# A change to a kernel

A Trainium2 kernel in Tile. Each change is traced through the code before it is run; then its result is given, and at the end why.

## The inputs

From the reference program:

~~~python
D_MODEL = 1024
BATCH = 1
SEQ = 1024
DEPTH = 1
N_MEM = 256
D_MIX = D_MODEL
D_A = D_MIX // 4
D_B = D_MIX // 4
D_C = D_MIX // 2
H_A = 4
H_B = 4
H_C = 4
DH_A = D_A // H_A
DH_B = D_B // H_B
DH_C = D_C // H_C
CHUNK = 128
CONV_B = 31
CONV_C = 4
CONV_F = 3
N_XHEADS = 4
DH_X = D_MODEL // N_XHEADS
D_FF = ((8 * D_MODEL // 3 + 255) // 256) * 256
D_IN = 2 * D_A + 2 * D_B + 2 * D_C + 2 * H_C
RMS_EPS = 1e-6
LN_EPS = 1e-5
kernel_name = "hybrid_gmlp_conformer_mlstm_trunk"
_drawn_inputs = setup_inputs
def setup_inputs(seed: int = 0) -> dict:
    key = jax.random.key(seed)
    ks = iter(jax.random.split(key, 48))
    def nrm(shape, scale):
        return jax.random.normal(next(ks), shape, jnp.float32) * scale
    L = DEPTH
    return {
        "x": nrm((BATCH, SEQ, D_MODEL), 1.0),
        "mem": nrm((BATCH, N_MEM, D_MODEL), 1.0),
        "norm_mix_g": 1.0 + nrm((L, D_MODEL), 0.02),
        "w_in": nrm((L, D_MODEL, D_IN), D_MODEL ** -0.5),
        "b_igate": nrm((L, H_C), 0.1),
        "b_fgate": jax.random.uniform(next(ks), (L, H_C), jnp.float32, 3.0, 6.0),
        "ln_a_g": 1.0 + nrm((L, D_A), 0.02),
        "ln_a_b": nrm((L, D_A), 0.02),
        "w_s": nrm((L, H_A, CHUNK, CHUNK), CHUNK ** -0.5),
        "b_s": 1.0 + nrm((L, H_A, CHUNK), 0.1),
        "conv_b_w": nrm((L, CONV_B, D_B), CONV_B ** -0.5),
        "conv_b_b": nrm((L, D_B), 0.02),
        "gn_b_g": 1.0 + nrm((L, D_B), 0.02),
        "gn_b_b": nrm((L, D_B), 0.02),
        "conv_c_w": nrm((L, CONV_C, D_C), CONV_C ** -0.5),
        "conv_c_b": nrm((L, D_C), 0.02),
        "w_q_c": nrm((L, H_C, DH_C, DH_C), DH_C ** -0.5),
        "w_k_c": nrm((L, H_C, DH_C, DH_C), DH_C ** -0.5),
        "w_v_c": nrm((L, H_C, DH_C, DH_C), DH_C ** -0.5),
        "hn_c_g": 1.0 + nrm((L, D_C), 0.02),
        "skip_c": 1.0 + nrm((L, D_C), 0.02),
        "w_out": nrm((L, D_MIX, D_MODEL), D_MIX ** -0.5),
        "norm_x_g": 1.0 + nrm((L, D_MODEL), 0.02),
        "norm_mem_g": 1.0 + nrm((L, D_MODEL), 0.02),
        "w_xq": nrm((L, D_MODEL, D_MODEL), D_MODEL ** -0.5),
        "w_xkv": nrm((L, D_MODEL, 2 * D_MODEL), D_MODEL ** -0.5),
        "w_xo": nrm((L, D_MODEL, D_MODEL), D_MODEL ** -0.5),
        "norm_ffn_g": 1.0 + nrm((L, D_MODEL), 0.02),
        "w_up": nrm((L, D_MODEL, 2 * D_FF), D_MODEL ** -0.5),
        "conv_f_w": nrm((L, CONV_F, D_FF), CONV_F ** -0.5),
        "conv_f_b": nrm((L, D_FF), 0.02),
        "w_down": nrm((L, D_FF, D_MODEL), D_FF ** -0.5),
        "final_g": 1.0 + nrm((D_MODEL,), 0.02),
    }
def setup_inputs(seed=0):
    import zlib
    import numpy as np
    out = dict(_drawn_inputs(seed))
    spreads = {}
    factors = {'norm_mix_g': 2.946,
     'b_igate': 192.335,
     'ln_a_g': 8.0,
     'ln_a_b': 8.0,
     'conv_b_b': 5.063,
     'gn_b_g': 8.0,
     'gn_b_b': 8.0,
     'conv_c_b': 4.638,
     'hn_c_g': 8.0,
     'skip_c': 8.0,
     'norm_x_g': 8.0,
     'norm_mem_g': 8.0,
     'norm_ffn_g': 13.346,
     'conv_f_b': 16.62,
     'final_g': 20.624}
    for name, (base, spread) in spreads.items():
        noise = np.random.default_rng([zlib.crc32(name.encode()), seed]).standard_normal(out[name].shape)
        drawn = base * np.exp(spread * noise) if base else spread * noise
        out[name] = __import__('jax').numpy.asarray(drawn.astype(out[name].dtype))
    for name, factor in factors.items():
        out[name] = (out[name] * factor).astype(out[name].dtype)
    return out
~~~

## The kernel

This version passes the check below. Parts that the changes do not touch are left out, as marked.

~~~python
from contextlib import ExitStack
import concourse.bass as bass
from concourse import mybir
from concourse.masks import make_identity
F32 = mybir.dt.float32
F32R = mybir.dt.float32r
AF = mybir.ActivationFunctionType
ALU = mybir.AluOpType
AX = mybir.AxisListType
PSUM = bass.MemoryType.PSUM
P = 128
D = 1024
KT = D // P
S = 1024
TN = 512
WARM = 11
TB = 512
NB = S // TB
NM = 256
NCH = S // P
HC = 4
NXH = 4
FF = 2816
NFF = FF // P
NCK = 2
NST = 8 * NCK
EPS_RMS = 1e-6
EPS_LN = 1e-5
LATER = 400
T4, T2 = 6, 4
YA, YB, YH = 4, 2, 4
SEQ = [("v",), ("gates",), ("conv", 0), ("conv", 1), ("head", 0), ("head", 1), ("out", 0), ("norm", 0),
       ("head", 2), ("u", 0), ("out", 1), ("out", 2), ("u", 1), ("norm", 1), ("head", 3), ("out", 3)]
TILES = dict(conv=lambda j: [4 + j, 6 + j], v=lambda: [2, 3], head=lambda j: [8 + j], out=lambda j: [12 + j],
             u=lambda j: [j])
XLOAD = [2, 3, 5, 7, 8, 9, 10, 11]
C_MIX, C_X, C_MEM, C_FFN, C_FIN = 0, 8, 16, 24, 32
C_CBW = 40
C_GNG = C_CBW + 62
C_GNB = C_GNG + 2
C_CCW = C_GNB + 2
C_CCB = C_CCW + 16
C_HNG = C_CCB + 4
C_SKIP = C_HNG + 4
C_CBB = C_SKIP + 4
C_CFW = C_CBB + 2
C_CFB = C_CFW + 3 * NFF
C_GATE = C_CFB + NFF
C_LNG = C_GATE + 8
C_LNB = C_LNG + 2
C_BS = C_LNB + 2
C_BM = C_BS + 256
C_SG = C_BM + 8
C_SN = C_SG + 2
C_ALL = C_SN + 4
HALF0, HALF1 = C_CBW, C_CBB
class Stream:
    def __init__(self, nc, pool, srcs, ahead):
        self.nc, self.pool, self.srcs, self.ahead = nc, pool, srcs, ahead
        self.made, self.at = [], 0
        self.raws, self.nraw = pool, 2
    def _issue(self, between=()):
        i = len(self.made)
        nc = self.nc
        src = self.srcs[i]
        raw = self.raws.tile([P, 1056], F32, tag="raw", name=f"raw{i}", bufs=self.nraw)
        if self.small(src):
            both = self.side.tile([P, 2, 512], F32R, tag="side", name=f"w{i}", bufs=2)
            hi, lo = both[:, 0], both[:, 1]
        else:
            hi = self.pool.tile([P, 1088], F32R, tag="whi", name=f"whi{i}")
            lo = self.pool.tile([P, 1088], F32R, tag="wlo", name=f"wlo{i}")
# ... lines 73 to 78 left out
        for j, (s, part) in enumerate(parts):
# ... lines 80 to 90 left out
    def small(src):
        return len(src.shape) == 3
    def fill(self):
        while len(self.made) < len(self.srcs):
            if sum(not self.small(src) for src in self.srcs[self.at:len(self.made)]) > self.ahead:
                break
            self._issue()
    def next(self):
        self.fill()
        self.at += 1
        return self.made[self.at - 1]
def trunk(ctx, tc, a, outT, outN):
    nc = tc.nc
    mm = nc.tensor.matmul
    V, A, G = nc.vector, nc.scalar, nc.gpsimd
    const = ctx.enter_context(tc.tile_pool(name="const", bufs=1))
    const.tile([P, 24], F32, name="pad")
    big = ctx.enter_context(tc.tile_pool(name="big", bufs=6))
    wstack = ExitStack()
    wst = wstack.enter_context(tc.tile_pool(name="wst", bufs=3))
    mixc = ExitStack()
    mconst = mixc.enter_context(tc.tile_pool(name="mconst", bufs=1))
    pacc = ctx.enter_context(tc.tile_pool(name="pacc", bufs=4, space=PSUM))
    pms = ctx.enter_context(tc.tile_pool(name="pms", bufs=4, space=PSUM))
    dram = ctx.enter_context(tc.tile_pool(name="dram", bufs=1, space=bass.MemoryType.DRAM))
    def acc_ps(name):
        return pacc.tile([P, TB], F32, tag="acc", name=name)
    def ms_ps(name):
        return pms.tile([P, TB], F32, tag="ms", name=name)
    start = ExitStack()
    sp = start.enter_context(tc.tile_pool(name="start", bufs=1))
    cst = const.tile([P, C_ALL], F32, name="cst")
    nc.sync.dma_start(out=cst[:, 0:C_CBW], in_=a["cst"][:, 0:C_CBW])
    memT = sp.tile([P, KT, NM], F32, name="memT")
    msrc = a["memT"].rearrange("(k p) m -> p k m", p=P)
    nc.sync.dma_start(out=memT[:, 0:2], in_=msrc[:, 0:2])
    wsT = mconst.tile([P, 4, P], F32, name="wsT")
    def col(c):
        return cst[:, c:c + 1]
    kvd = dram.tile([16, P, NM], F32, name="kvd")
# ... lines 131 to 140 left out
    def splitg(hi, lo, src, g):
        A.activation(out=hi, in_=src, func=AF.Identity, scale=g)
        V.scalar_tensor_tensor(out=lo, in0=src, scalar=g, in1=hi.bitcast(F32), op0=ALU.mult, op1=ALU.subtract)
    def split(hi, lo, src):
        A.copy(out=hi, in_=src)
        V.tensor_tensor(out=lo, in0=src, in1=hi.bitcast(F32), op=ALU.subtract)
    mhl = (sp.tile([P, KT, NM], F32R, name="mhi"), sp.tile([P, KT, NM], F32R, name="mlo"))
    def split_mem(ks):
        for k in ks:
            splitg(mhl[0][:, k], mhl[1][:, k], memT[:, k], col(C_MEM + k))
    def load_mem(k):
        nc.sync.dma_start(out=memT[:, k:k + 2], in_=msrc[:, k:k + 2])
    st.raws, st.nraw = sp, 4
    ones = const.tile([P, P], F32, name="ones")
    V.memset(ones, 1.0)
    ps = ms_ps("warm")
    for i in range(WARM):
        mm(ps[:, 0:P], lhsT=ones, rhs=ones, start=True, stop=True)
    scr = sp.tile([P, 1], F32, name="scr")
    A.activation(out=scr, in_=ones[:, 0:1], func=AF.Identity)
    split_mem(range(0, 2))
    st._issue([lambda: (load_mem(2), split_mem([2, 3])), lambda: (load_mem(4), split_mem([4, 5]))])
# ... lines 163 to 166 left out
    ident = const.tile([P, P], F32, name="ident")
    make_identity(nc, ident)
    onesr = const.tile([P, P], F32R, name="onesr")
    V.tensor_copy(out=onesr, in_=ones)
    mhalf = const.tile([P, 32], F32, name="mhalf")
    V.memset(mhalf, -0.5)
    def mm3(ps, w, x, ws, xs, first, last):
        mm(ps, lhsT=ws(w[0]), rhs=xs(x[0]), start=first, stop=False)
        mm(ps, lhsT=ws(w[0]), rhs=xs(x[1]), start=False, stop=False)
        mm(ps, lhsT=ws(w[1]), rhs=xs(x[0]), start=False, stop=last)
    def gemm(ps, w, x, ks=range(KT)):
        ks = list(ks)
        for i, k in enumerate(ks):
            mm3(ps, w, x, lambda t: t[:, k * P:(k + 1) * P], lambda t: t[:, k, :], i == 0, i == len(ks) - 1)
    def rstd(dst, src, mul, eps, n, pool, t=None):
        t = pool.tile([P, 32], F32, tag="rstd", name="rstd", bufs=2) if t is None else t
        V.tensor_scalar(out=t[:, :n], in0=src, scalar1=mul, scalar2=eps, op0=ALU.mult, op1=ALU.add)
        G.tensor_tensor(out=dst, in0=t[:, :n], in1=mhalf[:, :n], op=ALU.pow)
    def sumsq(acc, src, first, pool, eng=G):
        if first:
            A.activation(out=acc, in_=src, func=AF.Square)
        else:
            n = acc.shape[-1]
            sq = pool.tile([P, TB], F32, tag="sq", name="sq", bufs=2)
            A.activation(out=sq[:, :n], in_=src, func=AF.Square)
            eng.tensor_tensor(out=acc, in0=acc, in1=sq[:, :n], op=ALU.add)
    def rms_tok(rs, accs, nt, pool, spare=None):
        ps = ms_ps("ssq")
        for t in range(nt):
            for i, acc in enumerate(accs):
                mm(ps[:, t:t + 1], lhsT=acc[:, t * P:(t + 1) * P], rhs=ones[:, 0:1], start=i == 0,
                   stop=i == len(accs) - 1)
        rstd(rs, ps[:, 0:nt], 1.0 / D, EPS_RMS, nt, pool, spare)
    def rms_bc(dst, rs, nt, pool, tag="sq", dpool=None):
        ps = ms_ps("rsb")
        dg = (dpool or pool).tile([P, 4, P], F32, tag=tag, name="dg", bufs=dict(sq=2, t=3, t2=T2, u=4)[tag])
        V.tensor_tensor(out=dg[:, 0:nt], in0=ident[:, None, :].to_broadcast([P, nt, P]),
                        in1=rs[:, 0:nt, None].to_broadcast([P, nt, P]), op=ALU.mult)
        mm(ps[:, :nt * P], lhsT=ones, rhs=dg[:, 0:nt, :].rearrange("p t c -> p (t c)"), start=True, stop=True)
        if dst is None:
            return ps[:, :nt * P]
        A.copy(out=dst, in_=ps[:, :nt * P])
    x = [big.tile([P, KT, TB], F32, tag="b16", name=f"x{b}") for b in range(NB)]
    xsrc = a["xT"].rearrange("(k p) t -> p k t", p=P)
    sqm = sp.tile([P, NM], F32, name="sqm")
    for k in range(KT):
        sumsq(sqm, memT[:, k], k == 0, sp)
    rsm = sp.tile([P, 2], F32, name="rsm")
    rsmb = sp.tile([P, NM], F32, name="rsmb")
    rs1 = const.tile([P, NCH], F32, name="rs1")
    rsb = const.tile([P, NB, TB], F32, name="rsb")
    hn = [(big.tile([P, KT, TB], F32R, tag="b16", name=f"h1hi{b}"),
           big.tile([P, KT, TB], F32R, tag="b16", name=f"h1lo{b}")) for b in range(NB)]
    sqx = [sp.tile([P, TB], F32, name=f"sqx{b}") for b in range(NB)]
    wait = []
    for n in range(16):
        w = st.next()
        if n in XLOAD:
# ... lines 225 to 230 left out
        if n < 8:
            ps = acc_ps("kv")
            gemm(ps[:, :NM], w, mhl)
            def put(n=n, ps=ps):
                kv = rsb[:, n // 2 % 2, n % 2 * NM:(n % 2 + 1) * NM]
                V.tensor_tensor(out=kv, in0=ps[:, :NM], in1=rsmb, op=ALU.mult)
                nc.scalar.dma_start(out=kvd[4 * (n // 2) + n % 2], in_=kv)
            wait.append(put)
        else:
            if n == 8:
                pv = [ms_ps("pv0"), ms_ps("pv1"), acc_ps("pv2"), acc_ps("pv3")]
            k = n - 8
            for i, ps in enumerate(pv):
                m, f = i // 2, i % 2
                mm3(ps, mhl, w, lambda t: t[:, k, m * P:(m + 1) * P], lambda t: t[:, f * TB:(f + 1) * TB],
                    k == 0, k == KT - 1)
        if n == 1:
            rms_tok(rsm, [sqm], 2, sp)
        if n == 2:
            rms_bc(rsmb, rsm, 2, sp)
        if n > 1:
            for f in wait:
                f()
            wait = []
        if n == 12:
            st.raws, st.nraw = wst, 2
        if n - 2 in XLOAD:
            k = XLOAD.index(n - 2)
            for b in range(NB):
                splitg(hn[b][0][:, k], hn[b][1][:, k], x[b][:, k], col(C_MIX + k))
                sumsq(sqx[b], x[b][:, k], k == 0, sp)
    for i, ps in enumerate(pv):
        m, f = i // 2, i % 2
        vs = rsb[:, f] if m == 0 else sp.tile([P, TB], F32, tag="sq", name="vs", bufs=2)
        A.activation(out=vs, in_=ps, func=AF.Identity, scale=rsm[:, m:m + 1])
        for j in range(2):
            nc.scalar.dma_start(out=kvd[4 * (2 * f + j) + 2 + m], in_=vs[:, j * NM:(j + 1) * NM])
    for b in range(NB):
        rms_tok(rs1[:, 4 * b:4 * b + 4], [sqx[b]], 4, sp)
    blk64 = mconst.tile([P, P], F32, name="blk64")
    V.memset(blk64, 0.0)
    V.memset(blk64[0:64, 0:64], 1.0 / 64)
    V.memset(blk64[64:128, 64:128], 1.0 / 64)
    bm = cst[0:32, C_BM:C_BM + 8]
    selg = mconst.tile([16, P], F32R, name="selg")
    for g in range(2):
        V.tensor_scalar(out=selg[:, 64 * g:64 * g + 64], in0=ones[0:16, 0:64], scalar1=cst[0:16, C_SG + g:C_SG + g + 1],
                        scalar2=None, op0=ALU.mult)
    seln = mconst.tile([64, 4, P], F32R, name="seln")
    for h in range(4):
        V.tensor_scalar(out=seln[:, h], in0=ones[0:64, :], scalar1=cst[0:64, C_SN + h:C_SN + h + 1], scalar2=None,
                        op0=ALU.mult)
    V.tensor_scalar(out=cst[:, HALF0:HALF1], in0=cst[:, HALF0:HALF1], scalar1=0.5, scalar2=None, op0=ALU.mult)
    start.close()
    mix = ExitStack()
    mp = mix.enter_context(tc.tile_pool(name="mix", bufs=2, reuse_waits="tile"))
    def t4(name, bufs=None):
        return mp.tile([P, 1040], F32, tag="t4", name=name, bufs=T4)
    def t2(name):
        return mp.tile([P, TB], F32, tag="t2", name=name, bufs=T2)
# ... lines 291 to 293 left out
    y = [big.tile([P, KT, TB], F32, tag="b16", name=f"y{b}") for b in range(NB)]
    def small(name, n, p=P, bufs=1):
        return mp.tile([p, n], F32, name=name, bufs=bufs)
    emt, atok, wg, dec = small("emt", 32), small("atok", 32), small("wg", 32), small("dec", 32)
    mb = small("mb", 64)
    Mb = mp.tile([64, NCH, P], F32R, name="Mb", bufs=1)
    def blockrows(dst, src):
        n = src.shape[0]
        V.tensor_tensor(out=dst, in0=src[:, None, :].to_broadcast([n, NCH, P]),
                        in1=bm[0:n, :, None].to_broadcast([n, NCH, P]), op=ALU.mult)
    gif = small("gif", 64)
    def gating():
        itok, ftok = gif[:, 0:32], gif[:, 32:64]
        lab, lmn, lf = small("lab", 32), small("lmn", 32), small("lf", 32)
        A.activation(out=lab, in_=ftok, func=AF.Abs)
        A.activation(out=lab, in_=lab, func=AF.Exp, scale=-1.0)
        A.activation(out=lab, in_=lab, func=AF.Ln, bias=ones[:, 0:1])
        V.tensor_scalar(out=lmn, in0=ftok, scalar1=0.0, scalar2=None, op0=ALU.min)
        V.tensor_tensor(out=lf, in0=lmn, in1=lab, op=ALU.subtract)
        yield
        ps = ms_ps("grow")
# ... lines 315 to 317 left out
        A.copy(out=grow, in_=ps[0:32, 0:256])
        gx = t2("gx")
        bc, ar, cm, Mr = (gx[0:32, i * P:(i + 1) * P] for i in range(4))
        V.tensor_tensor_scan(out=bc, data0=ones[0:32, :], data1=grow[:, P:], initial=0.0, op0=ALU.mult, op1=ALU.add)
        V.tensor_tensor(out=ar, in0=grow[:, 0:P], in1=bc, op=ALU.subtract)
        V.tensor_tensor_scan(out=cm, data0=ar, data1=ar, initial=-3.0e38, op0=ALU.max, op1=ALU.max)
        yield
        ps = ms_ps("r1")
# ... lines 326 to 328 left out
        A.copy(out=r1, in_=ps[0:1, 0:64])
# ... lines 330 to 339 left out
        ps = ms_ps("mb")
        mm(ps[:, 0:64], lhsT=ones[0:1, :], rhs=r2, start=True, stop=True)
        A.copy(out=mb, in_=ps[:, 0:64])
        ps = ms_ps("mc")
        mm(ps[0:32, 0:1], lhsT=r2[:, 0:32], rhs=ones[0:1, 0:1], start=True, stop=True)
        mcol = small("mcol", 1, 32)
        A.copy(out=mcol, in_=ps[0:32, 0:1])
# ... lines 347 to 349 left out
        ps = ms_ps("tk")
        nc.tensor.transpose(ps[:, 0:32], bc, ident[0:32, 0:32])
        nc.tensor.transpose(ps[:, 32:64], ar, ident[0:32, 0:32])
        A.activation(out=emt, in_=ps[:, 0:32], func=AF.Exp, scale=-1.0)
        A.copy(out=atok, in_=ps[:, 32:64])
        V.tensor_tensor(out=wg, in0=atok, in1=mb[:, 32:64], op=ALU.subtract)
        A.activation(out=wg, in_=wg, func=AF.Exp)
        V.tensor_tensor(out=dec, in0=mb[:, 0:32], in1=mb[:, 32:64], op=ALU.subtract)
        A.activation(out=dec, in_=dec, func=AF.Exp)
        Mh = mp.tile([32, P], F32R, tag="mhgh", name="Mh", bufs=1)
# ... lines 360 to 364 left out
    def flush():
        todo, deferred[:] = deferred[:], []
        for f in todo:
            f()
    def staged(gen):
        def step():
            try:
                next(gen)
            except StopIteration:
                return
            deferred.append(step)
        step()
    def ztile(evac):
        w = st.next()
        for b in range(NB):
            ps = acc_ps("z")
            gemm(ps, w, hn[b])
            evac(b, ps)
            flush()
    def scaled(dst, b, ps):
        V.tensor_tensor(out=dst, in0=ps, in1=rsb[:, b], op=ALU.mult)
    def silu2(dst, u, th):
        V.scalar_tensor_tensor(out=dst, in0=th, scalar=1.0, in1=u, op0=ALU.add, op1=ALU.mult)
    def head(j):
        r0 = 8 * j
        wqkv = mp.tile([P, 3, P], F32, tag="wqkv", name="wqkv", bufs=2)
# ... lines 391 to 393 left out
        def qk():
            ps = ms_ps("qk")
            mm(ps[:, 0:P], lhsT=wqkv[:, 0], rhs=wqkv[:, 1], start=True, stop=True)
            A.activation(out=wqkv[:, 0], in_=ps[:, 0:P], func=AF.Copy, scale=float(P) ** -0.5)
# ... lines 398 to 431 left out
        def oc_evac(b, ps):
            bs = slice(b * TB, (b + 1) * TB)
            scaled(oc[:, bs], b, ps)
            A.activation(out=oc[:, bs], in_=oc[:, bs], func=AF.Tanh, scale=0.5)
# ... lines 436 to 464 left out
        st6 = mp.tile([P, NCH, 6], F32, tag="st6", name="st6")
        mv = mp.tile([P, NCH, 2], F32, tag="mv", name="mv")
        C = None
        for g0, g1 in ((0, 3), (3, 6), (6, 8)):
# ... lines 469 to 475 left out
            for c in range(g0, g1):
# ... lines 477 to 479 left out
                if c < NCH - 1:
                    Cn = mp.tile([P, 129], F32, tag="C", name="C", bufs=3)
# ... lines 482 to 486 left out
                    C = Cn
# ... lines 488 to 492 left out
    def head_out(j, oc, oc_evac, num3, mv):
        r0 = 8 * j
        ztile(oc_evac)
        dm = mp.tile([P, NCH], F32, tag="dm", name="dm")
# ... lines 497 to 500 left out
        vr = mp.tile([P, NCH], F32, tag="vr", name="vr")
        V.tensor_tensor(out=vr, in0=mv[:, :, 1], in1=dm, op=ALU.mult)
        V.tensor_tensor(out=vr, in0=vr, in1=dm, op=ALU.mult)
        rr = mp.tile([P, NCH], F32, tag="rr", name="rr")
        rstd(rr, vr, 1.0, EPS_LN, NCH, mp)
        V.tensor_tensor(out=rr, in0=rr, in1=dm, op=ALU.mult)
        mr = mp.tile([P, NCH], F32, tag="mr", name="mr")
# ... lines 508 to 511 left out
        def finish_head():
            for _ in range(YH):
                yield
            for b in range(NB):
                ps = ms_ps("hT")
                for c in range(4):
                    nc.tensor.transpose(ps[:, c * P:(c + 1) * P], num3[:, 4 * b + c, 0:P], ident)
                yj = y[b][:, 4 + j]
                A.activation(out=yj, in_=yj, func=AF.Copy, scale=col(C_SKIP + j))
                V.scalar_tensor_tensor(out=yj, in0=ps, scalar=col(C_HNG + j), in1=yj, op0=ALU.mult, op1=ALU.add)
                V.scalar_tensor_tensor(out=yj, in0=oc[:, b * TB:(b + 1) * TB], scalar=1.0, in1=yj,
                                       op0=ALU.add, op1=ALU.mult)
        staged(finish_head())
    gv = mp.tile([P, 2, NCH], F32, name="gv", bufs=1)
    gr = small("gr", 16)
    grT = small("grT", P, 16)
    geo = mp.tile([P, 2, 16], F32, name="geo", bufs=1)
# ... lines 529 to 532 left out
    def cb(name):
        return mp.tile([P, 1056], F32, tag="cb", name=name, bufs=4)
    def pairs(v):
        return v.rearrange("p (m e) -> p m e", e=2)
    def conv_b(j):
        at = cb("a")
        yp = cb("yp")
        X = [yp[:, 0:528], yp[:, 528:1056]]
# ... lines 541 to 543 left out
        def g_evac(b, ps):
            th = t2("gth")
            scaled(th, b, ps)
            A.activation(out=th, in_=th, func=AF.Tanh, scale=0.5)
            silu2(yp.rearrange("p (e m) -> p m e", e=2)[:, 15 + b * 256:15 + (b + 1) * 256],
                  pairs(at[:, b * TB:(b + 1) * TB]), pairs(th))
# ... lines 550 to 554 left out
        u = [pairs(y[b][:, 2 + j]) for b in range(NB)]
        def taps(dst, src, ws, first=None):
            for i, wk in enumerate(ws):
                if i == 0 and first is None:
                    V.tensor_scalar(out=dst, in0=src[:, 0:TB], scalar1=wk, scalar2=None, op0=ALU.mult)
                else:
                    V.scalar_tensor_tensor(out=dst, in0=src[:, i:i + TB], scalar=wk, in1=dst, op0=ALU.mult,
                                           op1=ALU.subtract if i == 0 else ALU.add)
        with tc.high_priority(offset=-LATER):
# ... lines 564 to 576 left out
    def conv_b_out(j):
        def mean(b):
            u = y[b][:, 2 + j]
            ps = ms_ps("gnm")
            mm(ps, lhsT=blk64, rhs=u, start=True, stop=True)
            V.tensor_tensor(out=u, in0=u, in1=ps, op=ALU.subtract)
            sq = mp.tile([P, TB], F32, tag="tb", name="gsq", bufs=1)
            A.activation(out=sq, in_=u, func=AF.Square)
            return sq
        def var(b, sq):
            ps = ms_ps("gnv")
            for c in range(4):
                mm(ps[:, 2 * c:2 * c + 2], lhsT=sq[:, c * P:(c + 1) * P], rhs=blk64[:, 0:P:64], start=True, stop=True)
            V.tensor_copy(out=gv[:, :, 4 * b:4 * b + 4], in_=ps[:, 0:8].rearrange("p (c g) -> p g c", g=2))
        def finish_b():
# ... lines 592 to 601 left out
            gh = mp.tile([32, P], F32R, tag="mhgh", name="gh", bufs=1)[0:16]
# ... lines 603 to 605 left out
            for src in (gh.bitcast(F32), grT):
                g = mp.tile([P, 1040], F32R, tag="t4", name="Gb", bufs=T4)[0:16, 0:S]
# ... lines 608 to 611 left out
            for b in range(NB):
# ... lines 613 to 618 left out
                th = mp.tile([P, TB], F32, tag="tb", name="bth", bufs=1)
# ... lines 620 to 623 left out
    def gmlp():
        vt = [t4("vt0"), t4("vt1")]
        vt4 = [v[:, 0:1024].rearrange("p (c d) -> p c d", c=4) for v in vt]
        st6 = mp.tile([P, NCH, 6], F32, tag="st6", name="st6")
        mv = mp.tile([P, NCH, 2], F32, tag="mv", name="mv")
        wv2 = [st.next() for _ in range(2)]
        def bcast():
            yield
            for b in range(NB):
                rms_bc(rsb[:, b], rs1[:, 4 * b:4 * b + 4], 4, mp, "t2")
                yield
# ... lines 635 to 651 left out
        rv = mp.tile([P, NCH], F32, tag="rr", name="rv")
# ... lines 653 to 656 left out
        bs2 = mp.tile([P, 2, P], F32, name="bs2", bufs=1)
        ps = ms_ps("ws")
# ... lines 659 to 664 left out
        def spatial(b):
            for j in range(2):
                ps = ms_ps("sT")
                for c in range(4):
                    for i in range(2):
                        h = 2 * j + i
                        mm(ps[64 * i:64 * i + 64, c * P:(c + 1) * P], lhsT=vt4[b][:, c, 64 * h:64 * h + 64],
                           rhs=wsT[:, h], start=True, stop=True)
                V.scalar_tensor_tensor(out=y[b][:, j].rearrange("p (c t) -> p c t", c=4),
                                       in0=ps.rearrange("p (c t) -> p c t", c=4),
                                       scalar=col(C_LNG + j), in1=bs2[:, None, j].to_broadcast([P, 4, P]),
                                       op0=ALU.mult, op1=ALU.add)
        def finish_a():
            for _ in range(YA):
                yield
            for b in range(NB):
                spatial(b)
                yield
        staged(finish_a())
    def gmlp_out(j, b, ps):
        t = t2("gl")
        scaled(t, b, ps)
        A.activation(out=t, in_=t, func=AF.Gelu)
        V.tensor_tensor(out=y[b][:, j], in0=t, in1=y[b][:, j], op=ALU.mult)
    made = {}
    def make_head(j):
        made[j] = head(j)
# ... lines 692 to 700 left out
    ap = att.enter_context(tc.tile_pool(name="att", bufs=2, reuse_waits="tile"))
    st.side = ap
    def new_hl(name, b):
        return (big.tile([P, KT, TB], F32R, tag="b16", name=f"{name}hi{b}"),
                big.tile([P, KT, TB], F32R, tag="b16", name=f"{name}lo{b}"))
    def resid(b, n, ps, s=slice(0, TB)):
        V.tensor_tensor(out=h[b][:, n, s], in0=h[b][:, n, s], in1=ps, op=ALU.add)
    korder = [6, 1, 0, 2, 4, 5, 7, 3]
    rs2 = const.tile([P, NCH], F32, name="rs2")
    rsn = const.tile([P, NCH], F32, name="rsn")
    yhl, h, h2 = [], [], []
    def split_y(b, i):
        k = korder[i]
        split(yhl[b][0][:, k], yhl[b][1][:, k], y[b][:, k])
    def split_h(b, n):
        splitg(h2[b][0][:, n], h2[b][1][:, n], h[b][:, n], col(C_X + n))
    def q_part(b, d, wq, q):
        ps = acc_ps("q")
        gemm(ps, wq[d], h2[b])
        t = ap.tile([P, 2, TB], F32R, tag="q", name="q", bufs=6)
        split(t[:, 0], t[:, 1], ps)
        q[b].append((t[:, 0], t[:, 1]))
# ... lines 723 to 725 left out
    def load_h(b, n):
        nc.sync.dma_start(out=h[b][:, n], in_=xsrc[:, n, b * TB:(b + 1) * TB])
    h.append(big.tile([P, KT, TB], F32, tag="b16", name="h0"))
    yhl.append(new_hl("y", 1))
    def scales2(b, sqa):
        bs = slice(4 * b, 4 * b + 4)
        rms_tok(rs2[:, bs], [sqa], 4, ap)
        V.tensor_scalar(out=rsn[:, bs], in0=rs2[:, bs], scalar1=-1.0 / 16, scalar2=None, op0=ALU.mult)
        V.tensor_scalar(out=rs2[:, bs], in0=rs2[:, bs], scalar1=1.0 / 16, scalar2=None, op0=ALU.mult)
    sq2 = [rsb[:, b] for b in range(NB)]
    for b in range(NB):
# ... lines 737 to 753 left out
        if b == 0:
            h.append(big.tile([P, KT, TB], F32, tag="b16", name="h1"))
    for n in range(KT):
        split_h(1, n)
    ORDER = ["P1", "P6", "P5", "P7", "P2", "P4", "P3"]
    pending = []
    def catch_up():
        todo, pending[:] = pending[:], []
        for f in todo:
            f()
    def scores(b, q, kT):
        pT = (ap.tile([P, 2, TB], F32R, tag="phi", name="phi"), ap.tile([P, 2, TB], F32R, tag="plo", name="plo"))
        pt = []
        for t2 in range(2):
# ... lines 768 to 776 left out
            mx = ap.tile([P, 2], F32, tag="mx", name="mx")
            V.tensor_reduce(out=mx, in_=ps3, axis=AX.X, op=ALU.max)
            V.tensor_tensor(out=mx, in0=mx, in1=rsn[:, 4 * b + 2 * t2:4 * b + 2 * t2 + 2], op=ALU.mult)
            pr = ap.tile([P, 2, NM], F32, tag="pr", name="pr")
            sm = ap.tile([P, 2], F32, tag="sm", name="sm")
# ... lines 782 to 788 left out
            def turn(t2=t2, pr=pr):
                if t2 == 0:
                    pt.extend([ms_ps("pt0"), ms_ps("pt1")])
                for i in range(2):
                    for m in range(2):
                        t = 2 * t2 + i
                        nc.tensor.transpose(pt[m][:, t * P:(t + 1) * P], pr[:, i, m * P:(m + 1) * P], ident)
                if t2 == 1:
                    for m in range(2):
                        split(pT[0][:, m], pT[1][:, m], pt[m])
            pending.append(turn)
        return pT
    def att_out(b, Bt, pT, last=None, hook=None):
        for n in range(KT):
            if n == 4:
                catch_up()
            if n == 2 and hook is not None:
                hook()
            ps = acc_ps("ao")
            for m in range(2):
                mm3(ps, Bt, pT[m], lambda t: t[:, m, n * P:(n + 1) * P], lambda t: t, m == 0, m == 1)
            resid(b, n, ps)
            if last is not None:
                last(n)
    NSH = NXH - 1
    od = {p: dram.tile([P, NSH, TB], F32, name=f"od{p}") for p in ORDER}
    o3d = dram.tile([P, 2, TB], F32, name="o3d")
    def o_tile(name, n=4):
        return ap.tile([P, TB], F32, tag=f"o{n}", name=name, bufs=n)
    def o_part(hd, b, v, pT, o):
        for d in range(2):
# ... lines 820 to 822 left out
            if hd == NSH and b == 0:
                t = ap.tile([P, 2, TB], F32R, tag="q", name="o3", bufs=6)
# ... lines 825 to 834 left out
        def put(p, t):
            (nc.sync if hd == NSH - 1 else nc.gpsimd).dma_start(out=od[p][:, hd], in_=t)
# ... lines 837 to 859 left out
    for n in range(NSH - 1):
# ... lines 861 to 864 left out
        for b in range(NB):
            q_part(0, b, w, nq)
            pT.append(scores(b, q[b], kT))
        for b in range(NB):
            q_part(1, b, w, nq)
# ... lines 870 to 876 left out
    for b in range(NB):
        q_part(0, b, w, nq)
        pT.append(scores(b, q[b], kT))
    o_part(NSH - 1, 0, v, pT[0], o)
    kT = st.next()
# ... lines 882 to 884 left out
    w3 = big.tile([P, 2, 2, D], F32R, tag="b16", name="w3")
    for d in range(2):
        raw = wst.tile([P, 1056], F32, tag="raw", name="w3r", bufs=2)
# ... lines 888 to 893 left out
    o_part(NSH, 0, v, p3[0], o)
    p3.append(scores(1, nq[1], kT))
    att_out(0, (w3[:, 0], w3[:, 1]), [(o[d, 0][:, 0], o[d, 0][:, 1]) for d in range(2)])
    os_at = tc.cur_priority
    o_part(NSH, 1, v, p3[1], o)
    hd = [[dram.tile([P, TB], F32, name=f"hd{b}{n}") for n in range(KT)] for b in range(NB)]
    sq3 = [[rsb[:, b]] for b in range(NB)]
    rs3 = const.tile([P, NCH], F32, name="rs3")
    def scales3(b, pool, tag):
        bs = slice(4 * b, 4 * b + 4)
        rms_tok(rs3[:, bs], sq3[b], 4, pool)
        pending.append(lambda: rms_bc(rsb[:, b], rs3[:, bs], 4, pool, tag))
    def keep(b, new_tile, lone):
        done = []
        def last(n):
            nc.sync.dma_start(out=hd[b][n], in_=h[b][:, n])
            sq = new_tile() if done else sq3[b][0]
            A.activation(out=sq, in_=h[b][:, n], func=AF.Square)
            if len(done) >= KT - lone:
                sq3[b].append(sq)
            elif done:
                G.tensor_tensor(out=sq3[b][0], in0=sq3[b][0], in1=sq, op=ALU.add)
            done.append(n)
        return last
    att.close()
    wstack.close()
    fo = ExitStack()
    fp = {tag: fo.enter_context(tc.tile_pool(name=f"f{tag}", bufs=2, reuse_waits="tile"))
          for tag in ("w2", "s", "raw", "u")}
    fp["w1"] = fp["u"]
    fx = {p: fo.enter_context(tc.tile_pool(name=f"fx{p}", bufs=1, reuse_waits="tile")) for p in ("P4", "P3", "P2")}
    rs4 = const.tile([P, 4], F32, name="rs4")
    HB = TB
    W2 = dict(P1=("A", 0), P2=("A", 1), P6=("S", 0), P5=("S", 1), P7=("R", 0), P3=("R", 1), P4=("Z", 0))
    BANK = dict(P1="X", P2="X", P6="Y", P7="Y", P4="Y", P5="Z", P3="Z")
    def op_tile(name, extra=False):
        t = (opx if extra else big).tile([P, 2, 4, HB], F32R, tag="x16" if extra else "b16", name=name)
        return t[:, 0], t[:, 1]
    def fill_op(op, src, k0=0, k1=4):
        A.copy(out=op[0][:, k0:k1], in_=src)
        V.tensor_tensor(out=op[1][:, k0:k1], in0=src, in1=op[0][:, k0:k1].bitcast(F32), op=ALU.subtract)
    class Unit:
        def __init__(self, pool, name, load, take, nk=4, nraw=3):
            self.pool, self.name, self.load, self.take = pool, name, load, take
            self.width, self.nraw = nk * P, nraw
            self.w, self.ps, self.u3 = {}, {}, None
        def tile(self, tag, bufs, n, dt=F32):
            return self.pool[tag].tile([P, n, self.width] if dt == F32 else [P, 2, n, self.width], dt, tag=tag,
                                  name=f"{tag}{self.name}", bufs=bufs)
        def fetch(self):
            self.raw = [self.tile("raw", self.nraw, 2) for i in range(2)]
            for i in range(2):
                self.load(i, self.raw[i])
        def part(self, key, src, n, t=None):
            t = t or self.tile(f"w{n}", 4 if n == 2 else 1, n, F32R)
            A.copy(out=t[:, 0], in_=src)
            V.tensor_tensor(out=t[:, 1], in0=src, in1=t[:, 0].bitcast(F32), op=ALU.subtract)
            self.w[key] = t
        def prep_a(self):
            self.part("A", self.raw[0], 2)
        def prep_s(self):
            r, v = self.raw
            s = self.tile("s", 1 if self.nraw == 2 else 2, 2)
            V.tensor_tensor(out=s[:, 1], in0=v[:, 0], in1=v[:, 1], op=ALU.add)
            V.tensor_tensor(out=s[:, 0], in0=s[:, 1], in1=r[:, 0], op=ALU.subtract)
            self.part("S", s, 2)
            self.s = s
        def prep_r(self):
            r, v = self.raw
            s = r if self.nraw == 2 else self.tile("s", 2, 2)
            V.tensor_tensor(out=s[:, 0], in0=r[:, 0], in1=v[:, 0], op=ALU.subtract)
            V.tensor_tensor(out=s[:, 1], in0=r[:, 1], in1=self.s[:, 0], op=ALU.subtract)
            self.part("R", s, 2)
        def prep_z(self):
            self.part("Z", self.raw[1][:, 1:2], 1)
        def prod(self, p, op):
            bank = BANK[p]
            first = p in ("P1", "P6", "P5")
            if first:
                self.ps[bank] = ms_ps(f"{bank}{self.name}") if bank == "Z" else acc_ps(f"{bank}{self.name}")
            ps = self.ps[bank]
            key, i = W2[p]
            w = self.w[key][:, :, i]
            n = op[0].shape[1]
            for k in range(n):
                for j, (wi, xi) in enumerate(((0, 0), (0, 1), (1, 0))):
                    mm(ps, lhsT=w[:, wi, k * P:(k + 1) * P], rhs=op[xi][:, k], start=first and k == 0 and j == 0,
                       stop=k == n - 1 and j == 2, skip_group_check=True)
            self.take(self, p)
    UB = [6]
    def u_tile(name):
        return fp["u"].tile([P, HB], F32, tag="u", name=name, bufs=UB[0])
    def sums(u, p, c11, c12, c21, c22):
        ps = u.ps[BANK[p]]
# ... lines 988 to 1003 left out
    def part_in(hi, lo, src):
        nc.sync.dma_start(out=lo.bitcast(F32), in_=src)
        def part():
            A.copy(out=hi, in_=lo.bitcast(F32))
            V.tensor_tensor(out=lo, in0=lo.bitcast(F32), in1=hi.bitcast(F32), op=ALU.subtract)
        return part
    loaded = []
    def behind(n):
        while len(loaded) > n:
            loaded.pop(0)()
    def run(u, nxt, ops, hooks={}, order=ORDER):
# ... lines 1015 to 1029 left out
        def load(i, raw):
            nc.sync.dma_start(out=raw.rearrange("p a b -> p (a b)"), in_=a["w_ox"][j + 4 * i])
        def add(b, n, x):
            V.tensor_tensor(out=h[b][:, n], in0=h[b][:, n], in1=x, op=ALU.add)
# ... lines 1034 to 1061 left out
    keep0 = keep(0, lambda: u_tile("sq"), 2)
    ounits = [ox_unit(j) for j in range(4)]
    with tc.high_priority(offset=tc.cur_priority - ox_at):
        ounits[0].fetch()
        ounits[0].prep_a()
    with tc.high_priority(offset=tc.cur_priority - os_at):
# ... lines 1068 to 1070 left out
    OX = ("P1", "P6", "P5", "P7", "P4", "P2", "P3")
    for i, p in enumerate(OX):
        pool, tag = (fx[p], "x") if p in fx else (big, "b16")
        t = pool.tile([P, 2, NSH, HB], F32R, tag=tag, name=f"o{p}")
# ... lines 1075 to 1084 left out
    def get_o3():
        t = big.tile([P, 2, 2, TB], F32R, tag="b16", name="o3")
        loaded.append(part_in(t[:, 0], t[:, 1], o3d))
        lastw["o"] = [(t[:, 0, d], t[:, 1, d]) for d in range(2)]
    def get_w3():
        t = big.tile([P, 2, 2, D], F32R, tag="b16", name="w3")
        for d in range(2):
            for c in (slice(0, HB), slice(HB, D)):
                raw = u_tile("w3r")
                nc.sync.dma_start(out=raw, in_=a["w_xo"][d][:, c])
                loaded.append(lambda d=d, c=c, raw=raw: split(t[:, 0, d, c], t[:, 1, d, c], raw))
        lastw["w"] = t[:, 0], t[:, 1]
    run(ounits[3], None, ops, dict(P1=get_o3, P6=get_w3, P7=lambda: behind(4), P2=lambda: behind(2),
                                   P4=lambda: behind(0)), ("P1", "P6", "P7", "P2", "P4"))
    rms_tok(rs3[:, 0:4], sq3[0], 4, None, u_tile("rstd"))
    norm_at = tc.cur_priority
    for p in ("P5", "P3"):
# ... lines 1102 to 1106 left out
    opx = ffn.enter_context(tc.tile_pool(name="opx", bufs=1, reuse_waits="tile"))
    ffn.enter_context(tc.tile_pool(name="rpad", bufs=1, side="right")).tile([P, 56], F32, name="rpad")
    fp = {tag: ffn.enter_context(tc.tile_pool(name=f"g{tag}", bufs=2, reuse_waits="tile", side=side))
          for tag, side in (("raw", "right"), ("w2", "right"), ("u", "left"))}
    fp["s"] = fp["w1"] = fp["u"]
    ups = ExitStack()
    up = ups.enter_context(tc.tile_pool(name="up", bufs=2, reuse_waits="tile"))
    gp = up.tile([P, 2 + S], F32, name="gp", bufs=1)
    G.memset(gp[:, 0:2], 0.0)
    gd = [{p: dram.tile([P, 4, HB], F32, name=f"gd{c}{p}") for p in ORDER} for c in range(NCK)]
    gr = [dram.tile([P, S], F32, name=f"gr{f}") for f in range(NST, NFF)]
    gate = {}
    def glu(f):
        cv = up.tile([P, S], F32, tag="cv", name="cv")
        A.activation(out=cv, in_=gp[:, 0:S], func=AF.Identity, scale=col(C_CFW + 3 * f), bias=col(C_CFB + f))
# ... lines 1122 to 1124 left out
        A.activation(out=cv, in_=cv, func=AF.Gelu)
# ... lines 1126 to 1130 left out
        if f % 2 == 1:
# ... lines 1132 to 1134 left out
            def put(p, t):
                nc.sync.dma_start(out=gd[c][p][:, m], in_=t)
            def t_tile(name):
                return up.tile([P, HB], F32, tag="t", name=name, bufs=3)
# ... lines 1139 to 1152 left out
    def up_unit(f):
        def load(i, raw):
            nc.sync.dma_start(out=raw.rearrange("p a b -> p (a b)"), in_=a["w_up"][f + i * NFF])
        def val():
            if f not in gate:
                gate[f] = up.tile([P, S], F32, tag="val", name="val", bufs=1)
            return gate[f]
        def take(u, p):
            sums(u, p, lambda: gp[:, 2:2 + HB], lambda: gp[:, 2 + HB:2 + S], lambda: val()[:, 0:HB],
                 lambda: val()[:, HB:S])
            if p == "P3":
                glu(f)
        return Unit(fp, f"u{f}", load, take)
    units = [up_unit(f) for f in range(NFF)]
    def norm(b, n):
        V.scalar_tensor_tensor(out=h[b][:, n], in0=h[b][:, n], scalar=col(C_FFN + n), in1=rsb[:, b],
                               op0=ALU.mult, op1=ALU.mult)
    def tsub(out, x, y):
        V.tensor_tensor(out=out, in0=x, in1=y, op=ALU.subtract)
    def fill(op, src, halves=((0, 2), (2, 4))):
        for k0, k1 in halves:
            fill_op(op, src[:, k0:k1], k0, k1)
    u0, u1 = units[0:2]
    with tc.high_priority(offset=tc.cur_priority - glu_at):
        for u in (u0, u1):
            u.fetch()
    first = u1.tile("w2", 4, 2, F32R)
    with tc.high_priority(offset=tc.cur_priority - part_at):
        u0.part("A", u0.raw[0], 2)
        u0.part("V", u0.raw[1], 2)
    def plain(u, key, kb, op, ps):
        w = u.w[key][:, :, kb]
        for k in range(4):
            for j, (wi, xi) in enumerate(((0, 0), (0, 1), (1, 0))):
                mm(ps, lhsT=w[:, wi, k * P:(k + 1) * P], rhs=op[xi][:, k], start=kb == 0 and k == 0 and j == 0,
                   stop=kb == 1 and k == 3 and j == 2)
    def pair(u, kb, op, pss):
        for key, ps in zip("AV", pss):
            plain(u, key, kb, op, ps)
    def banks(u):
        return [acc_ps(f"{key}{u.name}") for key in "AV"]
    def scale0():
        with tc.high_priority(offset=tc.cur_priority - norm_at):
            rms_bc(rsb[:, 0], rs3[:, 0:4], 4, up, "u", fp["u"])
    ops = {}
    att_out(1, lastw["w"], lastw["o"], keep(1, lambda: up.tile([P, HB], F32, tag="t", name="sq", bufs=3), 3), scale0)
    ops["P1"], ops["P2"] = op_tile("oB11"), op_tile("oB21")
    for q, p in ((0, "P1"), (4, "P2")):
        with tc.high_priority(offset=tc.cur_priority - norm_at if q == 0 else 0):
            for k in range(0, 4, 2):
                for n in (q + k, q + k + 1):
                    norm(0, n)
                fill_op(ops[p], h[0][:, q + k:q + k + 2], k, k + 2)
    u1.part("A", u1.raw[0], 2, first)
    u1.part("V", u1.raw[1], 2)
    c0 = [ms_ps(f"{key}u0") for key in "AV"]
    plain(u0, "A", 0, ops["P1"], c0[0])
    scales3(1, up, "t")
# ... lines 1211 to 1214 left out
    val0 = up.tile([P, S], F32, tag="val", name="val", bufs=1)
    A.copy(out=gp[:, 2:2 + HB], in_=c0[0])
    A.copy(out=val0[:, 0:HB], in_=c0[1])
    B12, ops["P3"] = op_tile("oB12"), op_tile("oB22")
    for q, op in ((0, B12), (4, ops["P3"])):
        for k in range(0, 4, 2):
            for n in (q + k, q + k + 1):
                norm(1, n)
            fill_op(op, h[1][:, q + k:q + k + 2], k, k + 2)
    c1 = banks(u1)
    pair(u1, 0, ops["P1"], c1)
    pair(u1, 1, ops["P2"], c1)
    held = [up.tile([P, HB], F32, tag="t", name="held", bufs=3) for _ in range(2)]
    for t, ps in zip(held, c1):
        A.copy(out=t, in_=ps)
    units[2].fetch()
    d0, d1 = banks(u0), banks(u1)
    pair(u0, 0, B12, d0)
    for k in (0, 2):
        tsub(h[0][:, k:k + 2], h[1][:, k:k + 2], h[0][:, k:k + 2])
    ops["P5"] = op_tile("oT1", True)
    fill(ops["P5"], h[0][:, 0:4])
    for k in (0, 2):
# ... lines 1238 to 1240 left out
    t4s = [u_tile("t4") for _ in range(4)]
    for k, t in enumerate(t4s):
        tsub(t, h[0][:, 4 + k], h[1][:, 4 + k])
    pair(u1, 0, B12, d1)
    ops["P6"] = op_tile("oT2")
    fill(ops["P6"], h[1][:, 4:8])
    pair(u0, 1, ops["P3"], d0)
    A.copy(out=gp[:, 2 + HB:2 + S], in_=d0[0])
    A.copy(out=val0[:, HB:S], in_=d0[1])
    units[2].prep_s()
    ops["P7"] = op_tile("oT3")
    fill(ops["P7"], h[1][:, 0:4])
    pair(u1, 1, ops["P3"], d1)
    gate[0] = val0
    glu(0)
    ops["P4"] = op_tile("oT4")
    for k, t in enumerate(t4s):
        fill_op(ops["P4"], t[:, None], k, k + 1)
    A.copy(out=gp[:, 2:2 + HB], in_=held[0])
    A.copy(out=gp[:, 2 + HB:2 + S], in_=d1[0])
    val1 = up.tile([P, S], F32, tag="val", name="val", bufs=1)
    A.copy(out=val1[:, 0:HB], in_=held[1])
    A.copy(out=val1[:, HB:S], in_=d1[1])
# ... lines 1264 to 1267 left out
    def down_unit(c, j):
        def load(i, raw):
            nc.sync.dma_start(out=raw.rearrange("p a b -> p (a b)"), in_=a["w_dn"][c, j + 4 * i])
        def take(u, p):
            made = {}
            def out(b, n):
                def f():
                    made[b, n] = dn.tile([P, HB], F32, tag="c", name="c", bufs=3)
                    return made[b, n]
                return f
            sums(u, p, out(0, j), out(1, j), out(0, j + 4), out(1, j + 4))
            for (b, n), t in made.items():
                G.dma_start(out=hd[b][n], in_=t, accum_op=ALU.add)
        return Unit(fp, f"d{c}{j}", load, take)
    dunits = [down_unit(c, j) for c in range(NCK) for j in range(4)]
    def refill(c, new):
        def hook(p):
            def f():
                new[p] = op_tile(f"g{c}{p}", p == "P6")
                loaded.append(part_in(*new[p], gd[c][p]))
                behind(2)
            return f
        return {p: hook(p) for p in ORDER}
# ... lines 1291 to 1296 left out
    fw = fin.enter_context(tc.tile_pool(name="fw", bufs=2, reuse_waits="tile"))
    dns = ExitStack()
    dn = dns.enter_context(tc.tile_pool(name="dn", bufs=2, reuse_waits="tile"))
    ws, gts, wraw = [], [], []
    NR = NFF - NST
    def w_in_last():
        raw = fp["raw"].tile([P, 2, HB], F32, tag="raw", name="rw", bufs=3)
        w1 = raw.rearrange("p a b -> p (a b)")
        i = len(wraw)
        nc.sync.dma_start(out=w1, in_=a["w_down"][NST + i])
        wraw.append(w1)
    def w_part():
        i = len(ws)
        t = (fw if i < 2 else fp["w2"]).tile([P, 2, 2, HB], F32R, tag="w2", name="wf", bufs=2 if i < 2 else 4)
        w = t.rearrange("p a b c -> p a (b c)")
        A.copy(out=w[:, 0], in_=wraw[i])
        V.tensor_tensor(out=w[:, 1], in0=wraw[i], in1=w[:, 0].bitcast(F32), op=ALU.subtract)
        ws.append((w[:, 0], w[:, 1]))
    def g_in_last(n=1):
        gt = big.tile([P, 2, 2, S], F32R, tag="b16", name="gt")
        for i in range(2):
            loaded.append(part_in(gt[:, 0, i], gt[:, 1, i], gr[2 * len(gts) + i]))
        gts.append((gt[:, 0], gt[:, 1]))
# ... lines 1320 to 1331 left out
    fe = fin.enter_context(tc.tile_pool(name="fin", bufs=2, reuse_waits="tile"))
    h = [big.tile([P, KT, TB], F32, tag="b16", name=f"hf{b}") for b in range(NB)]
# ... lines 1334 to 1337 left out
    def take_up():
        todo, later[:] = later[:], []
        for f in todo:
            f()
    def finish(sqa):
        rms_tok(rs4, [sqa], 4, fe)
        o = big.tile([P, KT, TB], F32, tag="b16", name="o")
        def write():
            ps = rms_bc(None, rs4, 4, fe)
            for n in range(KT):
                V.scalar_tensor_tensor(out=o[:, n], in0=h[0][:, n], scalar=col(C_FIN + n), in1=ps,
                                       op0=ALU.mult, op1=ALU.mult)
                nc.sync.dma_start(out=outT[n * P:(n + 1) * P], in_=o[:, n])
        later.append(write)
    sqa = fe.tile([P, TB], F32, name="sqf", bufs=1)
# ... lines 1353 to 1362 left out
    gfin = fp["raw"].tile([P, 2, HB], F32, tag="raw", name="gfin", bufs=3).rearrange("p a b -> p (a b)")
    nc.sync.dma_start(out=gfin, in_=a["gfin"])
    ht = opx.tile([P, 4, D], F32, tag="x16", name="ht")
# ... lines 1366 to 1372 left out
    for i in range(4):
        t = TB + i * P
        ss = fe.tile([P, 5], F32, tag="ss", name="ss")
# ... lines 1376 to 1391 left out
        A.activation(out=h0, in_=h0, func=AF.Copy, scale=ss[:, 4:5])
# ... lines 1393 to 1401 left out
    def cols(v):
        return v.reshape(-1, P).T
    def ntiles(w):
        k, n = w.shape
        return np.ascontiguousarray(w.reshape(k // P, P, n // P, P).transpose(2, 1, 0, 3)).reshape(n // P, P, k)
    def full(v):
        return np.broadcast_to(v, (P,) + v.shape).reshape(P, -1)
# ... lines 1409 to 1448 left out
def kernel(**inputs):
# ... lines 1450 to 1455 left out
    args = {k: nc.dram_tensor(k, v.shape, mybir.dt.from_np(v.dtype), kind="ExternalInput").ap()
            for k, v in arrays.items()}
    outT = nc.dram_tensor("outT", (D, S - TN), F32, kind="ExternalOutput").ap()
    outN = nc.dram_tensor("outN", (TN, D), F32, kind="ExternalOutput").ap()
# ... lines 1460 to 1466 left out
~~~

## The check

Each version is built for the chip and then run in the instruction-level simulator with its race detector on. The run must end, and the outputs must be finite and agree with the reference within bounds. A version can fail by a data race, a semaphore race, a deadlock, NaN or inf, wrong values, a read of memory that it has not written, or a refusal by the build. The simulator fills memory that was never written with NaN and refuses most reads of bytes that still belong to an earlier tile. Tile gives a tile its slot at its first write; tiles of one tag take their slots in the order in which the code first writes them, while other ready work may be reordered; a deadlock over slots is found when the kernel is built.

## Change 1, to the kernel above

~~~diff
--- before.py
+++ after.py
@@ -192,10 +192,10 @@
             eng.tensor_tensor(out=acc, in0=acc, in1=sq[:, :n], op=ALU.add)
     def rms_tok(rs, accs, nt, pool, spare=None):
         ps = ms_ps("ssq")
-        for t in range(nt):
-            for i, acc in enumerate(accs):
-                mm(ps[:, t:t + 1], lhsT=acc[:, t * P:(t + 1) * P], rhs=ones[:, 0:1], start=i == 0,
-                   stop=i == len(accs) - 1)
+        for i, acc in enumerate(accs):
+            for t in range(nt):
+                mm(ps[:, t:t + 1], lhsT=acc[:, t * P:(t + 1) * P], rhs=ones[:, 0:1], start=i == 0 and t == 0,
+                   stop=i == len(accs) - 1, skip_group_check=True)
         rstd(rs, ps[:, 0:nt], 1.0 / D, EPS_RMS, nt, pool, spare)
     def rms_bc(dst, rs, nt, pool, tag="sq", dpool=None):
         ps = ms_ps("rsb")
@@ -218,7 +218,7 @@
     hn = [(big.tile([P, KT, TB], F32R, tag="b16", name=f"h1hi{b}"),
            big.tile([P, KT, TB], F32R, tag="b16", name=f"h1lo{b}")) for b in range(NB)]
     sqx = [sp.tile([P, TB], F32, name=f"sqx{b}") for b in range(NB)]
-    wait = []
+    wait, lone = [], [[], []]
     for n in range(16):
         w = st.next()
         if n in XLOAD:
@@ -258,7 +258,12 @@
             k = XLOAD.index(n - 2)
             for b in range(NB):
                 splitg(hn[b][0][:, k], hn[b][1][:, k], x[b][:, k], col(C_MIX + k))
-                sumsq(sqx[b], x[b][:, k], k == 0, sp)
+                if k < KT - 2:
+                    sumsq(sqx[b], x[b][:, k], k == 0, sp)
+                else:
+                    sq = sp.tile([P, TB], F32, tag="sql", name="sql", bufs=4)
+                    A.activation(out=sq, in_=x[b][:, k], func=AF.Square)
+                    lone[b].append(sq)
     for i, ps in enumerate(pv):
         m, f = i // 2, i % 2
         vs = rsb[:, f] if m == 0 else sp.tile([P, TB], F32, tag="sq", name="vs", bufs=2)
@@ -266,7 +271,7 @@
         for j in range(2):
             nc.scalar.dma_start(out=kvd[4 * (2 * f + j) + 2 + m], in_=vs[:, j * NM:(j + 1) * NM])
     for b in range(NB):
-        rms_tok(rs1[:, 4 * b:4 * b + 4], [sqx[b]], 4, sp)
+        rms_tok(rs1[:, 4 * b:4 * b + 4], [sqx[b]] + lone[b], 4, sp)
     blk64 = mconst.tile([P, P], F32, name="blk64")
     V.memset(blk64, 0.0)
     V.memset(blk64[0:64, 0:64], 1.0 / 64)
@@ -944,8 +949,8 @@
             self.raw = [self.tile("raw", self.nraw, 2) for i in range(2)]
             for i in range(2):
                 self.load(i, self.raw[i])
-        def part(self, key, src, n, t=None):
-            t = t or self.tile(f"w{n}", 4 if n == 2 else 1, n, F32R)
+        def part(self, key, src, n):
+            t = self.tile(f"w{n}", 4 if n == 2 else 1, n, F32R)
             A.copy(out=t[:, 0], in_=src)
             V.tensor_tensor(out=t[:, 1], in0=src, in1=t[:, 0].bitcast(F32), op=ALU.subtract)
             self.w[key] = t
@@ -1176,7 +1181,8 @@
     with tc.high_priority(offset=tc.cur_priority - glu_at):
         for u in (u0, u1):
             u.fetch()
-    first = u1.tile("w2", 4, 2, F32R)
+    with tc.high_priority(offset=-100):
+        u1.part("A", u1.raw[0], 2)
     with tc.high_priority(offset=tc.cur_priority - part_at):
         u0.part("A", u0.raw[0], 2)
         u0.part("V", u0.raw[1], 2)
@@ -1203,7 +1209,6 @@
                 for n in (q + k, q + k + 1):
                     norm(0, n)
                 fill_op(ops[p], h[0][:, q + k:q + k + 2], k, k + 2)
-    u1.part("A", u1.raw[0], 2, first)
     u1.part("V", u1.raw[1], 2)
     c0 = [ms_ps(f"{key}u0") for key in "AV"]
     plain(u0, "A", 0, ops["P1"], c0[0])
~~~

### Trace

1. The diff, hunk by hunk:
   - `rms_tok`: the loops swap so `i` is outer and `t` inner. `start` is true only at i=0, t=0; `stop` at the last acc; `skip_group_check=True` is added. It touches one "ms" bank, columns 0..nt-1.
   - `wait, lone = [], [[], []]`: a new Python list.
   - Start loop: for k=6 and 7 the squares go to new tiles, tag "sql", bufs=4, in `sp`.
   - `rms_tok(rs1...)` takes `[sqx[b]] + lone[b]`, three accs.
   - `Unit.part`: parameter `t` is removed.
   - `first = u1.tile(...)` is replaced by `u1.part("A", u1.raw[0], 2)` under `high_priority(offset=-100)`, ahead of u0's parts. Tag "w2", 4 slots.
   - The late `u1.part("A", ..., first)` is removed.

2. `rms_tok` with one acc and nt=4: do columns without `start` come out right? The tile is [P, 512] fp32, 2048 bytes, one whole bank. At t=0 the output is [128,1]: M=128, so all four quadrants are written. The Trainium skill, in its PSUM page, says a `first_mm` matmul clears the written bits of the entire 2 KiB bank on those quadrants, and that a later matmul without it overwrites where the bit is clear. Columns 1, 2 and 3 therefore overwrite on first touch, whatever the bank's last user left. With nt=2 (`rsm`) it is the same.

3. Three accs: i=0 writes columns 0..3 (start, then three overwrites) and sets their bits. At i=1, t=0 the bit of column 0 is set, so it adds; t=1..3 add likewise. At i=2 all four add again, with `stop` true. No second start occurs, so no partial sum loses its bits. Each column ends as the sum of three products with `ones[:, 0:1]`.

4. Could t=1 run ahead of the only `start`? At i=0 all four matmuls read the same `acc`, so their input is ready together, and two TensorE instructions on one bank keep queue order under Tile. TensorE's matmuls start and finish in program order by the skill's tensor page. Column t at i=1 rewrites the bytes of column t at i=0, a tracked dependency. `rstd` reads `ps[:, 0:nt]` and so depends on every column's last write. `sq3[b]` passes longer lists through this same function, and the same arithmetic covers them.

5. The sql tiles by hand. `XLOAD` is [2,3,5,7,8,9,10,11]; the branch runs at n=4,5,7,9,10,11,12,13 for k=0..7. At n=4, k=0: `sumsq(..., True)` writes `sqx[b]` whole. A middle trip, n=9, k=3, adds through tag "sq". At n=12 (k=6) two sql tiles are written, b=0 and 1; at n=13 (k=7) two more. Four tiles and four slots, so none waits for another's release. ACT writes each fully, [P,512], before `rms_tok` reads `acc[:, t*P:(t+1)*P]`, t up to 3, ending at 512. `lone[0]` holds k=6 and 7 of b=0, `lone[1]` those of b=1. All eight k are counted once. `keep` has a parameter also called `lone`; it shadows only inside that function.

6. Lifetime: the reads come before `start.close()`, and the pool opened next waits on the tiles it overlays. The fp32 sums are merely associated differently, so the values do not shift materially.

7. Space in the start phase, bytes per partition. const: 96 + 506*4=2024 + three of 512 + 128 + 4096 + small, about 8,000. big: 6*16384=98,304. wst: 6*4352=26,112 plus raw 2*4224=8,448. mconst: 2048+512+512+2048=5,120. sp: 8192+16384 for memory and its split, raw 4*4224=16,896, sqm and rsmb 2,048, sqx 4,096, sq 4,096, rstd 256, small 64: about 52,030. Together about 198,000; adding sql's 8,192 gives roughly 206,200 against about 212,800. More than 6 KiB stays free on the printed tiles. Omitted start lines might hold a tile; they are not guessed.

8. Second area: does moving `u1.part("A")` make a slot cycle? "raw" has 3 slots; two fetches want four tiles: u0.raw0, u0.raw1, u1.raw0, u1.raw1. The fourth waits for a release. `u1.part("A")` reads only u1.raw0, the third slot, which needs no release within this tag.

9. "w2" is now first written in the order u1.A, u0.A, u0.V, u1.V. The low priority of u1.A can hold u0.A back, since u0.A comes after it in the tag. Is that circular? u1.A waits for u1.raw0's DMA, issued ahead of u1.raw1's, and for older memory users that precede it in code. It does not wait for u0.A, att_out or the norms. Then u0.A can run, the end of u1.A or of u0.A frees a raw slot, u1.raw1 loads, and `u1.part("V")` can run. The chain is raw0s, u1.A, then u0.A and u1.raw1 in either order, then u1.V: acyclic. A priority delays a ready instruction but does not remove it.

10. A later "w2" user: `units[2].prep_s()`, after `pair(u0, 1, ops["P3"], d0)`. All of u0's products are in code before it, so u0.A or u0.V is released. Even if the slot of u1.A had to be the one, its last reader is `pair(u1, 1, ops["P3"], d1)`, whose operands (d1, P3, u1's weights) do not need `S`; no loop forms.

11. Names: `first` is no longer read in printed code; after this point `first` in `prod` is local. The printed `part` callers pass three arguments. `run` is partly left out, so its calls cannot be checked. `u1.w["A"]` is set earlier than its first use in `pair(u1, 0, ops["P1"], c1)`, same data, same key. The ACT copy and VectorE subtract are the same instructions as before, SBUF only.

12. Weighing: no fault was followed to a failure. The riskiest new access is the unstarted write into columns 1..3 of the "ssq" bank, closed by `start=i == 0 and t == 0` clearing the whole bank on all four quadrants first. The next risk is the w2 order, closed by u1.A needing only `u1.raw[0]`. Remaining doubt lies in start-phase space in unseen lines and in slot scheduling. The forecast is that the version will pass.

Verdict before the run: it passes the check (chance of passing: 78 in 100).

### Result

The version passed the check.

## Why change 1 passed

A near version produced NaN or inf:

~~~text
NonfiniteError: dt.float32@nM_1649_set:[[512, 128], [1, 128]]_acted has 105 nonfinite elements, 0.640869140625%
~~~

From that version to this one:

~~~diff
--- before.py
+++ after.py
@@ -195,5 +195,5 @@
         for i, acc in enumerate(accs):
             for t in range(nt):
-                mm(ps[:, t:t + 1], lhsT=acc[:, t * P:(t + 1) * P], rhs=ones[:, 0:1], start=i == 0,
+                mm(ps[:, t:t + 1], lhsT=acc[:, t * P:(t + 1) * P], rhs=ones[:, 0:1], start=i == 0 and t == 0,
                    stop=i == len(accs) - 1, skip_group_check=True)
         rstd(rs, ps[:, 0:nt], 1.0 / D, EPS_RMS, nt, pool, spare)
~~~

The easiest place to break is the swapped loop in `rms_tok`: one bank now holds up to four columns whose sums are open together. The rule comes from the Trainium skill's PSUM page: a starting matmul clears the written bits, not the data, of the whole 2 KiB bank on the quadrants it writes. A matmul without it overwrites where the bit is clear and adds where it is set.

With `start=i == 0 and t == 0` the only clear comes first. Columns 1 to 3 then overwrite at i=0, and all four add at i=1 and i=2.

The near version starts at every `t`. After i=0 only column 3 keeps its bit, so at i=1 columns 0 to 2 overwrite and lose `sqx[b]`, six of the eight squares; column 3 stays right. The `rs3` calls, with three and four accumulators, lose `sq3[b][0]` likewise.

The one-line difference ties the failure to this. The message names 105 nonfinite elements (0.640869140625% is 105 of 16384), not the route: likely wrong scales blowing up later. The kernel before the change had the same `start=i == 0`, safe there because `t` was outer: each column finished before the next start.

The trace in hindsight. The forecast was right. Steps 2 and 3 decided it: one whole-bank clear, first-touch overwrites, then adds. The near run confirms that a start per column breaks it. Recounted: the eight `XLOAD` trips, four "sql" tiles in four slots, 506 constant columns, and about 206,200 of about 212,800 bytes. Step 4 rests its order on the queue and on ready inputs, without seeing the scheduler's order. Step 7 leaves out unseen start lines, and step 11 leaves `run` unseen. The pass settles the space doubt and the slot-order doubt of steps 8 to 10 for this build. Nothing here was run on a chip.

To carry over. When loops are swapped so that several accumulating columns of one PSUM bank are open together on the same quadrants, check that only the first matmul in that bank on those quadrants starts (or, on trn2, that none does after a memset to 0), since each start clears the written bits of every column in the quadrants it writes.
